# A change to a kernel

A Trainium2 kernel in Tile. Each change is traced through the code before it is run; then its result is given, and at the end why.

## The inputs

From the reference program:

~~~python
D_MODEL = 1024
BATCH = 1
SEQ = 512
DEPTH = 2
DEC_BATCH = 8
DEC_SEQ = 8
PAST_LEN = 4096
PAGE_SIZE = 128
D_RNN = D_MODEL
N_RNN_BLOCKS = 16
RNN_BLOCK = D_RNN // N_RNN_BLOCKS
CONV_A_WIDTH = 4
C_LRU = 8.0
D_SC = D_MODEL
CONV_B_WIDTH = 3
PROJ_COLS = D_RNN + 3 * D_SC + 2 * D_MODEL
N_KEYS = 128
N_EXPERTS = N_KEYS * N_KEYS
PEER_HEADS = 8
D_KEY = 256
D_KEY_HALF = D_KEY // 2
TOPK = 16
PEER_BLOCK = 128
EPS = 1e-6
kernel_name = "hybrid_rglru_shortconv_peer_step"
_drawn_inputs = setup_inputs
def setup_inputs(seed: int = 0) -> dict:
    key = jax.random.key(seed)
    ks = jax.random.split(key, 32)
    D = D_MODEL
    f32 = jnp.float32
    def nrm(k, shape, s):
        return jax.random.normal(k, shape, f32) * s
    a0 = jax.random.uniform(ks[18], (DEPTH, D_RNN), f32, 0.9, 0.999)
    a_base = a0 ** (1.0 / C_LRU)
    rg_lambda = jnp.log(a_base) - jnp.log1p(-a_base)
    return {
        'x_prompt': nrm(ks[0], (BATCH, SEQ, D), 1.0),
        'x_sample': nrm(ks[1], (DEC_BATCH, DEC_SEQ, D), 1.0),
        'c_prompt': nrm(ks[2], (BATCH, D), 1.0),
        'c_sample': nrm(ks[3], (DEC_BATCH, D), 1.0),
        'state_conv_a': nrm(ks[4], (DEPTH, DEC_BATCH, CONV_A_WIDTH - 1, D_RNN), 1.0),
        'state_h': nrm(ks[5], (DEPTH, DEC_BATCH, D_RNN), 0.5),
        'state_conv_b': nrm(ks[6], (DEPTH, DEC_BATCH, CONV_B_WIDTH - 1, D_SC), 1.0),
        'w_ada': nrm(ks[7], (DEPTH, D, 6 * D), 0.5 * D ** -0.5),
        'b_ada': nrm(ks[8], (DEPTH, 6 * D), 0.02),
        'norm1': 1.0 + nrm(ks[9], (DEPTH, D), 0.02),
        'norm2': 1.0 + nrm(ks[10], (DEPTH, D), 0.02),
        'w_in': nrm(ks[11], (DEPTH, D, PROJ_COLS), D ** -0.5),
        'conv_a_w': nrm(ks[12], (DEPTH, CONV_A_WIDTH, D_RNN), CONV_A_WIDTH ** -0.5),
        'conv_a_b': nrm(ks[13], (DEPTH, D_RNN), 0.02),
        'rg_w_a': nrm(ks[14], (DEPTH, N_RNN_BLOCKS, RNN_BLOCK, RNN_BLOCK), RNN_BLOCK ** -0.5),
        'rg_b_a': nrm(ks[15], (DEPTH, D_RNN), 0.02),
        'rg_w_x': nrm(ks[16], (DEPTH, N_RNN_BLOCKS, RNN_BLOCK, RNN_BLOCK), RNN_BLOCK ** -0.5),
        'rg_b_x': nrm(ks[17], (DEPTH, D_RNN), 0.02),
        'rg_lambda': rg_lambda,
        'conv_b_w': nrm(ks[19], (DEPTH, CONV_B_WIDTH, D_SC), CONV_B_WIDTH ** -0.5),
        'w_out': nrm(ks[20], (DEPTH, D, D), D ** -0.5),
        'peer_w_q': nrm(ks[21], (DEPTH, D, PEER_HEADS * D_KEY), D ** -0.5),
        'peer_sub_keys': nrm(ks[22], (DEPTH, PEER_HEADS, 2, N_KEYS, D_KEY_HALF), D_KEY_HALF ** -0.5),
        'peer_u': nrm(ks[23], (DEPTH, N_EXPERTS, D), D ** -0.5),
        'peer_v': nrm(ks[24], (DEPTH, N_EXPERTS, D), 0.5 * PEER_HEADS ** -0.5),
        'final_norm': 1.0 + nrm(ks[25], (D,), 0.02),
    }
def setup_inputs(seed=0):
    import zlib
    import numpy as np
    out = dict(_drawn_inputs(seed))
    spreads = {}
    factors = {'norm2': 5.873, 'rg_b_a': 8.0, 'rg_b_x': 6.534, 'final_norm': 2.788}
    for name, (base, spread) in spreads.items():
        noise = np.random.default_rng([zlib.crc32(name.encode()), seed]).standard_normal(out[name].shape)
        drawn = base * np.exp(spread * noise) if base else spread * noise
        out[name] = __import__('jax').numpy.asarray(drawn.astype(out[name].dtype))
    for name, factor in factors.items():
        out[name] = (out[name] * factor).astype(out[name].dtype)
    return out
~~~

## The kernel

This version passes the check below. Parts that the changes do not touch are left out, as marked.

~~~python
from contextlib import ExitStack
import numpy as np
import concourse.bass as bass
import concourse.tile as tile
from concourse import mybir
from concourse.masks import make_identity
from concourse._compat import with_exitstack
# ... lines 8 to 13 stand in the diff
ALU = mybir.AluOpType
AX = mybir.AxisListType
P = 128
L = 2
D = 1024
KT = D // P
NP = 512
SB, ST = 8, 8
NS = SB * ST
T = NP + NS
TH = T // 2
NSEQ = 1 + SB
NEXP = 16384
TD = 384
NT = TD // P
NG = (T - TD) // 64
NA = 96
GI = 8
# ... lines 32 to 37 stand in the diff
                rgwa, rgwx, bufa, h0, bufb, uT, utab, vtab, o_y, o_ca, o_h, o_cb):
    nc = tc.nc
    V, S, G, PE, SY = nc.vector, nc.scalar, nc.gpsimd, nc.tensor, nc.sync
    cp = ctx.enter_context(tc.tile_pool(name="cp", bufs=1))
    st = ctx.enter_context(tc.tile_pool(name="st", bufs=3))
    ps = ctx.enter_context(tc.tile_pool(name="ps", bufs=2, space=bass.MemoryType.PSUM))
    dr = ctx.enter_context(tc.tile_pool(name="dr", bufs=1, space=bass.MemoryType.DRAM))
    def big(name):
        return ps.tile([P, 2, 512], F32, tag="big", bufs=3, name=name)
    def small(name, shape=(P, 512)):
        return ps.tile(list(shape), F32, tag="small", bufs=2, name=name)
    x = cp.tile([P, KT, T], F32, name="x")
    cs = cp.tile([P, KT, NSEQ], F32, name="cs")
    SY.dma_start(cs, cT)
    for k in range(0, KT, 2):
        SY.dma_start(x[:, k:k + 2, :], xT[:, k:k + 2, :])
    ident = cp.tile([P, P], F32, name="ident")
    make_identity(nc, ident)
    eye2 = cp.tile([P, 64], F32, name="eye2")
    V.tensor_tensor(out=eye2, in0=ident[:, 0:64], in1=ident[:, 64:128], op=ALU.add)
    ones = cp.tile([P, P], F32, name="ones")
    G.memset(ones, 1.0 / D)
    eps = cp.tile([P, 1], F32, name="eps")
    G.memset(eps, EPS)
    iota = cp.tile([P, P], F32, name="iota")
# ... lines 63 to 76 stand in the diff
        SY.dma_start(raw, src)
        return raw
    def mm_tokens(out, hi, lo, xh, xl):
        for k in range(KT):
            w = slice(k * P, (k + 1) * P)
            for (a, b) in ((hi, xh), (hi, xl), (lo, xh)):
                for q in range(2):
                    PE.matmul(out[:, q, 0:TH], a[:, w], b[:, k, q * TH:(q + 1) * TH],
                              start=(k == 0 and a is hi and b is xh), stop=(k == KT - 1 and a is lo))
    def view2(ap):
        return ap.rearrange("p (q t) -> p q t", q=2)
    def load_vecs(l):
# ... lines 89 to 134 stand in the diff
            G.tensor_tensor(out=ts, in0=x[:, k, NP:T], in1=rs[:, NP:T], op=ALU.mult)
            t3 = ts.rearrange("p (b t) -> p b t", b=SB)
            G.tensor_tensor(out=t3, in0=t3, in1=A[:, k, 1:NSEQ].unsqueeze(2).to_broadcast([P, SB, ST]), op=ALU.mult)
# ... lines 138 to 147 stand in the diff
            mgl = mh.tile([P, KT, T], F32R, name="mgl")
            with tc.tile_pool(name=f"mx{l}", bufs=1) as mx:
                mixer_in(l, vt, mod, mx, mgh, mgl)
            g1 = mod[:, 2 * KT:3 * KT, :]
            for pr in range(KT // 2):
                raw = load_pair(wout[l, pr], f"wo{l}_{pr}")
                for u in range(2):
                    k = 2 * pr + u
                    hi, lo = split_blk(raw[:, u, :], f"wo{l}_{k}")
                    po = big(f"po{l}_{k}")
                    mm_tokens(po, hi, lo, mgh, mgl)
                    residual(mh, f"o{l}_{k}", k, po, g1)
    def residual(pool, nm, k, po, g):
        V.scalar_tensor_tensor(out=x[:, k, 0:TH], in0=po[:, 0, 0:TH], scalar=g[:, k, 0:1], in1=x[:, k, 0:TH],
                               op0=ALU.mult, op1=ALU.add)
        V.scalar_tensor_tensor(out=x[:, k, TH:NP], in0=po[:, 1, 0:NP - TH], scalar=g[:, k, 0:1],
                               in1=x[:, k, TH:NP], op0=ALU.mult, op1=ALU.add)
        tmp = pool.tile([P, NS], F32, tag="rsd", bufs=2, name=f"rsd{nm}")
        V.tensor_tensor(out=tmp.rearrange("p (b t) -> p b t", b=SB),
                        in0=po[:, 1, NP - TH:TH].rearrange("p (b t) -> p b t", b=SB),
                        in1=g[:, k, 1:NSEQ].unsqueeze(2).to_broadcast([P, SB, ST]), op=ALU.mult)
        V.tensor_tensor(out=x[:, k, NP:T], in0=x[:, k, NP:T], in1=tmp, op=ALU.add)
    def mixer_in(l, vt, mod, mx, mgh, mgl):
        hnh = mx.tile([P, KT, T], F32R, name="hnh")
        hnl = mx.tile([P, KT, T], F32R, name="hnl")
# ... lines 173 to 182 left out
        for t_, d_ in ((rga, rgwa), (rgx, rgwx)):
# ... lines 184 to 195 left out
        V.scalar_tensor_tensor(out=e, in0=lam, scalar=-1.0, in1=lam, op0=ALU.mult, op1=ALU.min)
        S.activation(e, e, AF.Exp)
        V.tensor_scalar(out=z, in0=e, scalar1=2.0, scalar2=None, op0=ALU.add)
        V.reciprocal(z, z)
        V.tensor_tensor(out=z, in0=z, in1=e, op=ALU.mult)
        V.tensor_tensor(out=z2, in0=z, in1=z, op=ALU.mult)
        V.memset(cc, 1.0 / 19.0)
        for n in (17, 15, 13, 11, 9, 7, 5, 3, 1):
            V.tensor_tensor(out=cc, in0=cc, in1=z2, op=ALU.mult)
            V.tensor_scalar(out=cc, in0=cc, scalar1=1.0 / n, scalar2=None, op0=ALU.add)
        V.tensor_tensor(out=cc, in0=cc, in1=z, op=ALU.mult)
        V.tensor_scalar(out=z, in0=lam, scalar1=-1.0, scalar2=0.0, op0=ALU.mult, op1=ALU.max)
# ... lines 208 to 214 stand in the diff
            blks = []
            for pr in range(3):
                raw = load_pair(win[l, 3 * c + pr], f"wi{l}_{c}_{pr}")
                blks += [raw[:, 0, :], raw[:, 1, :]]
            def proj(g):
                hi, lo = split_blk(blks[g], f"wi{l}_{c}_{g}")
# ... lines 221 to 226 stand in the diff
            xs = mx.tile([P, SB, ST + 3], F32, tag="xs", bufs=1, name=f"xs{l}_{c}")
            G.memset(xp[:, 0:3], 0.0)
            G.tensor_copy(xs[:, :, 0:3], ba[:, c])
            pa = proj(0)
            S.activation(xp[:, 3:3 + TH], pa[:, 0, 0:TH], AF.Copy)
            S.activation(xp[:, 3 + TH:3 + NP], pa[:, 1, 0:NP - TH], AF.Copy)
            S.activation(xs[:, :, 3:3 + ST], pa[:, 1, NP - TH:TH].rearrange("p (b t) -> p b t", b=SB), AF.Copy)
            G.tensor_copy(ca_o[:, c, 0, :], xp[:, NP:NP + 3])
            G.tensor_copy(ca_o[:, c, 1:NSEQ, :], xs[:, :, ST:ST + 3])
# ... lines 236 to 251 left out
            for (o, w, b) in ((r, rga, O_RBA), (gi, rgx, O_RBX)):
                for q in range(2):
                    pg = small(f"pg{l}_{c}_{b}_{q}")
# ... lines 255 to 278 left out
            up = mx.tile([P, NP + 2], F32, tag="up", bufs=1, name=f"up{l}_{c}")
            us = mx.tile([P, SB, ST + 2], F32, tag="us", bufs=1, name=f"us{l}_{c}")
# ... lines 281 to 303 left out
            V.tensor_tensor(out=view2(yb), in0=view2(yb), in1=pb[:, :, 0:TH], op=ALU.mult)
            V.tensor_tensor(out=yb, in0=yb, in1=sgb, op=ALU.mult)
            V.tensor_tensor(out=yb, in0=yb, in1=sga, op=ALU.add)
            S.activation(mgh[:, c, :], yb, AF.Copy)
            V.tensor_tensor(out=mgl[:, c, :], in0=yb, in1=mgh[:, c, :].bitcast(F32), op=ALU.subtract)
        SY.dma_start(o_ca[l], ca_o)
        SY.dma_start(o_h[l], h_o)
        SY.dma_start(o_cb[l], cb_o)
    def peer(l, vt, mod):
        g2 = mod[:, 5 * KT:6 * KT, :]
# ... lines 314 to 326 stand in the diff
                    w = slice(k * P, (k + 1) * P)
                    for (a, b) in ((hi, h2h), (hi, h2l), (lo, h2h)):
# ... lines 329 to 394 stand in the diff
        V.max(out=sv[:, 0:8], in_=sc)
        V.max_index(out=si[:, 0:8], in_max=sv[:, 0:8], in_values=sc)
        s2 = pool.tile([P, P], F32, tag="s2", bufs=2, name=f"s2{nm}")
# ... lines 398 to 406 stand in the diff
                        in1=sv4[:, :, 1, :].unsqueeze(2).to_broadcast([P, nh, 16, 16]), op=ALU.add)
        fv = pool.tile([P, nh, 16], F32, tag="fv", bufs=2, name=f"fv{nm}")
        fi = pool.tile([P, nh, 16], U32, tag="fi", bufs=2, name=f"fi{nm}")
        for h in range(nh):
            V.max(out=fv[:, h, 0:8], in_=cand[:, h, :])
            V.max_index(out=fi[:, h, 0:8], in_max=fv[:, h, 0:8], in_values=cand[:, h, :])
            c2 = pool.tile([P, 256], F32, tag="c2", bufs=2, name=f"c2{nm}_{h}")
            V.match_replace(out=c2, in_to_replace=fv[:, h, 0:8], in_values=cand[:, h, :], imm_value=NEG)
            V.max(out=fv[:, h, 8:16], in_=c2)
            V.max_index(out=fi[:, h, 8:16], in_max=fv[:, h, 8:16], in_values=c2)
        ex = pool.tile([P, nh, 16], F32, tag="ex", bufs=1, name=f"ex{nm}")
        sm = pool.tile([P, nh], F32, tag="sm", bufs=1, name=f"sm{nm}")
        V.tensor_tensor(out=ex, in0=fv, in1=fv[:, :, 0:1].to_broadcast([P, nh, 16]), op=ALU.subtract)
# ... lines 420 to 429 stand in the diff
            if a == 0:
                V.tensor_scalar(out=pi, in0=fi, scalar1=4, scalar2=None, op0=ALU.logical_shift_right)
            else:
                V.tensor_scalar(out=pi, in0=fi, scalar1=15, scalar2=None, op0=ALU.bitwise_and)
            V.tensor_copy(pf, pi)
            eq = pool.tile([P, n, 16], BF16, tag="eq", bufs=1, name=f"eq{nm}_{a}")
# ... lines 436 to 518 stand in the diff
            raw = load_pair(uT[l, pr], f"u{l}_{pr}")
# ... lines 520 to 535 stand in the diff
    def phase_b(l, pb, g2, gd, ad, u_mm, pump):
        pv = [big(f"pvo{l}_{t}") for t in range(NT)]
        order = list(range(NA, P, GI)) + list(range(0, NA, GI))
        nblk = 0
        for i0 in order:
            gt = pb.tile([P, NCH, GI, 16], F32, tag="gt", bufs=2, name=f"gt{l}_{i0}")
            for n in range(NCH):
                SY.dma_start(gt[:, n], gd[n][:, i0:i0 + GI, :])
            at = None
            if i0 < NA:
                at = pb.tile([P, GI, TD], F32, tag="at", bufs=2, name=f"at{l}_{i0}")
                for n in range(GI // 2):
                    SY.dma_start(at[:, 2 * n:2 * n + 2, :], ad[i0 // 2 + n])
            for pr in range(GI // 2):
                vraw = load_pair(vtab[l * NEXP + (i0 + 2 * pr) * P:l * NEXP + (i0 + 2 * pr + 2) * P, :]
                                 .rearrange("(a j) d -> j a d", a=2), f"v{l}_{i0}_{pr}")
                uraw = load_pair(uT[l, i0 // 2 + pr], f"ub{l}_{i0}_{pr}") if at is None else None
# ... lines 553 to 565 stand in the diff
                    V.tensor_tensor(out=w.rearrange("p (n t) -> p n t", t=16),
                                    in0=act.rearrange("p (n t) -> p n t", t=16), in1=gt[:, :, i - i0, :], op=ALU.mult)
                    S.activation(wh, w, AF.Copy)
                    V.tensor_tensor(out=wl, in0=w, in1=wh.bitcast(F32), op=ALU.subtract)
                    for t in range(NT):
                        tk = slice(t * P, (t + 1) * P)
                        for (a, b) in ((wh, vh), (wh, vl), (wl, vh)):
                            for q in range(2):
                                PE.matmul(pv[t][:, q, :], a[:, tk], b[:, q * 512:(q + 1) * 512],
# ... lines 575 to 581 stand in the diff
            S.activation(yt.rearrange("p (q n) -> p q n", q=2), pv[t], AF.Copy)
            for q in range(2):
                pt = small(f"pyt{l}_{t}_{q}")
                for kk in range(4):
                    k = 4 * q + kk
                    PE.transpose(pt[:, kk * P:(kk + 1) * P], yt[:, k * P:(k + 1) * P], ident)
                for kk in range(4):
                    k = 4 * q + kk
# ... lines 590 to 598 stand in the diff
        rs = rstd_of(fp, "f")
        for k in range(KT):
            y = fp.tile([P, T], F32, tag="y", bufs=3, name=f"y{k}")
            V.scalar_tensor_tensor(out=y, in0=x[:, k, :], scalar=fn[:, k:k + 1], in1=rs, op0=ALU.mult, op1=ALU.mult)
            SY.dma_start(o_y[:, k, :], y)
# ... lines 604 to 607 left out
def _layout(i):
# ... lines 609 to 615 left out
    def pm(v, lead=()):
# ... lines 617 to 640 left out
def kernel(**inputs):
# ... lines 642 to 645 left out
    for name, a in _layout(inputs).items():
        arrays[f"in_{name}_dram"] = a
        args.append(nc.dram_tensor(f"in_{name}_dram", a.shape, mybir.dt.from_np(a.dtype), kind="ExternalInput").ap())
    for n, shape in enumerate(_OUTS):
        args.append(nc.dram_tensor(f"out_{n}_dram", shape, F32, kind="ExternalOutput").ap())
# ... lines 651 to 661 left out
~~~

## The check

Each version is built for the chip and then run in the instruction-level simulator with its race detector on. The run must end, and the outputs must be finite and agree with the reference within bounds. A version can fail by a data race, a semaphore race, a deadlock, NaN or inf, wrong values, a read of memory that it has not written, or a refusal by the build. The simulator fills memory that was never written with NaN and refuses most reads of bytes that still belong to an earlier tile. Tile gives a tile its slot at its first write; tiles of one tag take their slots in the order in which the code first writes them, while other ready work may be reordered; a deadlock over slots is found when the kernel is built. The race detector takes semaphore waits and drains, with what follows from them, as order. Queue order serves between TensorE's matmuls and transposes, except in the row-tile case below; on another engine it does not order a compute instruction's write after an earlier compute instruction's read, whatever the distance. It also counts as data races, when nothing orders them, two engines on one PSUM bank and 32-partition quadrant, reads included; two matmuls from different row tiles of one tiling mode into one bank and quadrant; and two Pool instructions in which different Q7 cores both read or both write the same 16 partitions, the cores being counted from each operand's start partition. A wait on an engine's compute instruction covers its earlier compute instructions. Most reads of SBUF or PSUM bytes last written under another tensor's name are refused, padding included.

## Change 1, to the kernel above

~~~diff
--- before.py
+++ after.py
@@ -8,6 +8,7 @@
 F32 = mybir.dt.float32
 F32R = mybir.dt.float32r
 BF16 = mybir.dt.bfloat16
+F16 = mybir.dt.float16
 I32 = mybir.dt.int32
 U32 = mybir.dt.uint32
 AF = mybir.ActivationFunctionType
@@ -32,6 +33,11 @@
 NCH = TD // 16
 EPS = 1e-6
 NEG = -3.0e38
+GS = 16384.0
+ROWS = 5
+SHARE_A, SHARE_B = 0.4, 0.3
+BP = (1, 1)
+QPUMP, APUMP, BPUMP = 16, 4, 3
 O_BADA, O_N1, O_N2, O_CAB, O_RBA, O_RBX, O_LAM, O_CAW, O_CBW, NV = 0, 48, 56, 64, 72, 80, 88, 96, 128, 152
 @with_exitstack
 def hybrid_step(ctx: ExitStack, tc: tile.TileContext, xT, cT, wada, vecs, fnorm, win, wout, wq, subk,
@@ -63,14 +69,24 @@
     G.iota(iota, pattern=[[1, P]], base=0, channel_multiplier=0, allow_small_or_imprecise_dtypes=True)
     io16 = cp.tile([P, 16], BF16, name="io16")
     V.tensor_copy(io16, iota[:, 0:16])
+    chl = cp.tile([P, KT, 2 * NSEQ], F32R, name="chl")
+    S.activation(chl[:, :, 0:NSEQ], cs, AF.Copy)
+    V.tensor_tensor(out=chl[:, :, NSEQ:2 * NSEQ], in0=cs, in1=chl[:, :, 0:NSEQ].bitcast(F32), op=ALU.subtract)
+    sel = cp.tile([2 * NSEQ, NSEQ], F32, name="sel")
+    V.tensor_tensor(out=sel, in0=ident[0:2 * NSEQ, 0:NSEQ], in1=ident[0:2 * NSEQ, NSEQ:2 * NSEQ], op=ALU.add)
     fn = cp.tile([P, KT], F32, name="fn")
     SY.dma_start(fn, fnorm)
-    lo_turn = [0]
-    def split_blk(raw, nm):
+    turn = [0.0]
+    def split_blk(raw, nm, pool_share=0.0):
         hi = st.tile([P, D], F32R, tag="hi", name=f"hi_{nm}")
         lo = st.tile([P, D], F32R, tag="lo", name=f"lo_{nm}")
         S.activation(hi, raw, AF.Copy)
-        V.tensor_tensor(out=lo, in0=raw, in1=hi.bitcast(F32), op=ALU.subtract)
+        turn[0] += pool_share
+        e = V
+        if turn[0] >= 1.0:
+            turn[0] -= 1.0
+            e = G
+        e.tensor_tensor(out=lo, in0=raw, in1=hi.bitcast(F32), op=ALU.subtract)
         return hi, lo
     def load_pair(src, nm):
         raw = st.tile([P, 2, D], F32, tag="raw", bufs=3, name=f"raw_{nm}")
@@ -89,46 +105,58 @@
         vt = cp.tile([P, NV], F32, tag="vecs", bufs=2, name=f"vecs{l}")
         SY.dma_start(vt, vecs[l])
         return vt
-    def ada(l, vt):
-        mod = cp.tile([P, 48, NSEQ], F32, tag="mod", bufs=2, name=f"mod{l}")
-        for ch in range(24):
+    mods = {}
+    def ada(l, vt, chunks):
+        if l not in mods:
+            mods[l] = cp.tile([P, 48, NSEQ], F32, tag="mod", bufs=2, name=f"mod{l}")
+        mod = mods[l]
+        for ch in chunks:
             raw = load_pair(wada[l, ch], f"ada{l}_{ch}")
-            wv = raw.rearrange("p a b -> p (a b)").rearrange("p (k n) -> p k n", k=KT)
+            hl = [split_blk(raw[:, u, :], f"ada{l}_{ch}_{u}", 0.34) for u in range(2)]
             pm = small(f"pm{l}_{ch}")
             for k in range(KT):
-                PE.matmul(pm[0:NSEQ, 0:256], cs[:, k, :], wv[:, k, :], start=(k == 0), stop=(k == KT - 1))
-            ms = cp.tile([NSEQ, 256], F32, tag="ms", bufs=2, name=f"ms{l}_{ch}")
-            S.activation(ms, pm[0:NSEQ, 0:256], AF.Copy)
+                hi, lo = hl[k // 4]
+                w = slice((k % 4) * 256, (k % 4 + 1) * 256)
+                for z in (hi, lo):
+                    PE.matmul(pm[0:2 * NSEQ, 0:256], chl[:, k, :], z[:, w], start=(k == 0 and z is hi),
+                              stop=(k == KT - 1 and z is lo))
+            ms = cp.tile([2 * NSEQ, 256], F32, tag="ms", bufs=2, name=f"ms{l}_{ch}")
+            S.activation(ms, pm[0:2 * NSEQ, 0:256], AF.Copy)
             pt = small(f"pt{l}_{ch}")
             for q in range(2):
-                PE.transpose(pt[:, q * 16:q * 16 + NSEQ], ms[:, q * P:(q + 1) * P], ident[0:NSEQ, 0:NSEQ])
+                PE.matmul(pt[:, q * 16:q * 16 + NSEQ], ms[:, q * P:(q + 1) * P], sel, start=True, stop=True)
             V.tensor_tensor(out=mod[:, 2 * ch:2 * ch + 2, :],
                             in0=pt[:, 0:32].rearrange("p (q s) -> p q s", q=2)[:, :, 0:NSEQ],
                             in1=vt[:, O_BADA + 2 * ch:O_BADA + 2 * ch + 2].unsqueeze(2).to_broadcast([P, 2, NSEQ]),
                             op=ALU.add)
         return mod
-    def rstd_of(pool, nm):
+    def rstd_of(pool, nm, tag=None):
+        def row(t_, bufs, n_):
+            if tag is None:
+                return pool.tile([P, T], F32, tag=t_, bufs=bufs, name=n_)
+            return pool.tile([P, T], F32, tag=tag[0], bufs=tag[1], name=n_)
         pv = big(f"pv{nm}")
         for k in range(KT):
-            sq = pool.tile([P, T], F32, tag="sq", bufs=2, name=f"sq{nm}_{k}")
+            sq = row("sq", 2, f"sq{nm}_{k}")
             S.activation(sq, x[:, k, :], AF.Square)
             for q in range(2):
                 PE.matmul(pv[:, q, 0:TH], ones, sq[:, q * TH:(q + 1) * TH], start=(k == 0), stop=(k == KT - 1))
-        sd = pool.tile([P, T], F32, tag="sd", bufs=1, name=f"sd{nm}")
-        rs = pool.tile([P, T], F32, tag="rs", bufs=1, name=f"rs{nm}")
+        sd = row("sd", 1, f"sd{nm}")
+        rs = row("rs", 1, f"rs{nm}")
         for q in range(2):
             S.activation(sd[:, q * TH:(q + 1) * TH], pv[:, q, 0:TH], AF.Sqrt, bias=eps[:, 0:1])
             V.reciprocal(rs[:, q * TH:(q + 1) * TH], sd[:, q * TH:(q + 1) * TH])
         return rs
-    def norm_mod(pool, mod, nrm, part, nm, xh, xl, keep=None):
+    def norm_mod(pool, mod, nrm, part, nm, put, tag=None):
         A = pool.tile([P, KT, NSEQ], F32, tag="A", bufs=1, name=f"A{nm}")
         sc = mod[:, (part + 1) * KT:(part + 2) * KT, :]
         V.scalar_tensor_tensor(out=A, in0=sc, scalar=1.0, in1=nrm.unsqueeze(2).to_broadcast([P, KT, NSEQ]),
                                op0=ALU.add, op1=ALU.mult)
         B = mod[:, part * KT:(part + 1) * KT, :]
-        rs = rstd_of(pool, nm)
+        rs = rstd_of(pool, nm, tag)
         for k in range(KT):
-            tmp = pool.tile([P, T], F32, tag="nt", bufs=2, name=f"nt{nm}_{k}")
+            tag_ = tag or ("nt", 2)
+            tmp = pool.tile([P, T], F32, tag=tag_[0], bufs=tag_[1], name=f"nt{nm}_{k}")
             V.scalar_tensor_tensor(out=tmp[:, 0:NP], in0=x[:, k, 0:NP], scalar=A[:, k, 0:1], in1=rs[:, 0:NP],
                                    op0=ALU.mult, op1=ALU.mult)
             ts = pool.tile([P, NS], F32, tag="nts", bufs=2, name=f"nts{nm}_{k}")
@@ -138,10 +166,7 @@
             G.tensor_tensor(out=tmp[:, NP:T].rearrange("p (b t) -> p b t", b=SB), in0=t3,
                             in1=B[:, k, 1:NSEQ].unsqueeze(2).to_broadcast([P, SB, ST]), op=ALU.add)
             S.activation(tmp[:, 0:NP], tmp[:, 0:NP], AF.Identity, bias=B[:, k, 0:1])
-            S.activation(xh[:, k, :], tmp, AF.Copy)
-            V.tensor_tensor(out=xl[:, k, :], in0=tmp, in1=xh[:, k, :].bitcast(F32), op=ALU.subtract)
-            if keep is not None:
-                G.tensor_copy(keep[:, k, :], tmp[:, TD:T])
+            put(k, tmp)
     def mixer(l, vt, mod):
         with tc.tile_pool(name=f"mh{l}", bufs=1) as mh:
             mgh = mh.tile([P, KT, T], F32R, name="mgh")
@@ -208,7 +233,10 @@
         V.scalar_tensor_tensor(out=cc, in0=cc, scalar=2.0, in1=z, op0=ALU.mult, op1=ALU.add)
         V.tensor_scalar(out=cn, in0=cc, scalar1=-8.0, scalar2=None, op0=ALU.mult)
         V.tensor_scalar(out=chf, in0=cc, scalar1=4.0, scalar2=None, op0=ALU.mult)
-        norm_mod(mx, mod, vt[:, O_N1:O_N1 + KT], 0, f"a{l}", hnh, hnl)
+        def put(k, tmp):
+            S.activation(hnh[:, k, :], tmp, AF.Copy)
+            V.tensor_tensor(out=hnl[:, k, :], in0=tmp, in1=hnh[:, k, :].bitcast(F32), op=ALU.subtract)
+        norm_mod(mx, mod, vt[:, O_N1:O_N1 + KT], 0, f"a{l}", put)
         def work(c, nm, bufs=1):
             return mx.tile([P, T], F32, tag=nm, bufs=bufs, name=f"{nm}{l}_{c}")
         for c in range(KT):
@@ -221,6 +249,9 @@
                 o = big(f"pj{l}_{c}_{g}")
                 mm_tokens(o, hi, lo, hnh, hnl)
                 return o
+            if l == 0:
+                ada(0, vt, range(8 + 2 * c, 10 + 2 * c))
+                ada(1, vts[1], range(3 * c, 3 * c + 3))
             def v(off, n=1):
                 return vt[:, off + c * n:off + (c + 1) * n]
             xp = mx.tile([P, NP + 3], F32, tag="xp", bufs=1, name=f"xp{l}_{c}")
@@ -314,13 +345,19 @@
         gd = [dr.tile([P, P, 16], F32, name=f"gd{l}_{n}") for n in range(NCH)]
         ad = [dr.tile([P, 2, TD], F32, name=f"ad{l}_{n}") for n in range(NA // 2)]
         with tc.tile_pool(name=f"pg{l}", bufs=1) as pg:
-            h2h = pg.tile([P, KT, T], F32R, name="h2h")
-            h2l = pg.tile([P, KT, T], F32R, name="h2l")
-            gidx = [pg.tile([P, 64], I32, name=f"gidx{g}") for g in range(NG)]
-            gate = [pg.tile([P, 64], F32, name=f"gate{g}") for g in range(NG)]
-            keep = pg.tile([P, KT, T - TD], F32, name="keep")
-            with tc.tile_pool(name=f"pn{l}", bufs=1) as pn:
-                norm_mod(pn, mod, vt[:, O_N2:O_N2 + KT], 3, f"b{l}", h2h, h2l, keep=keep)
+            h2h = pg.tile([P, KT, TD], F32R, name="h2h")
+            h2l = pg.tile([P, KT, TD], F32R, name="h2l")
+            gidx = pg.tile([P, NG, 4, 16], I32, name="gidx")
+            gate = pg.tile([P, NG, 4, 16], F32, name="gate")
+            dot = pg.tile([P, NG, 4, 16], F32, name="dot")
+            xt = {}
+            gtasks = []
+            gpos = [0]
+            def pump(n):
+                while n > 0 and gpos[0] < len(gtasks):
+                    gtasks[gpos[0]]()
+                    gpos[0] += 1
+                    n -= 1
             def u_mm(i, hi, lo):
                 pu = small(f"pu{l}_{i}")
                 for k in range(KT):
@@ -329,66 +366,58 @@
                         PE.matmul(pu[:, 0:TD], a[:, w], b[:, k, 0:TD],
                                   start=(k == 0 and a is hi and b is h2h), stop=(k == KT - 1 and a is lo))
                 return pu
-            def gather_tasks(g):
-                xt = pg.tile([P, D], F32, tag="xt", bufs=1, name=f"xt{l}_{g}")
-                dot = pg.tile([P, 64], F32, tag="dot", bufs=2, name=f"dot{l}_{g}")
-                acc = pg.tile([P, D], F32, tag="acc", bufs=1, name=f"acc{l}_{g}")
-                def rows():
-                    for q in range(2):
-                        pt = small(f"pxt{l}_{g}_{q}")
-                        for kk in range(4):
-                            k = 4 * q + kk
-                            dup = pg.tile([P, 2, 64], F32, tag="dup", bufs=2, name=f"dup{l}_{g}_{k}")
-                            G.tensor_copy(dup, keep[:, k, g * 64:(g + 1) * 64].unsqueeze(1).to_broadcast([P, 2, 64]))
-                            PE.transpose(pt[:, kk * P:(kk + 1) * P], dup.rearrange("p a b -> p (a b)"), ident)
-                        S.activation(xt[:, q * 512:(q + 1) * 512], pt, AF.Copy)
-                def udot(s):
-                    ur = pg.tile([P, D], F32, tag="rows", bufs=4, name=f"ur{l}_{g}_{s}")
-                    G.indirect_dma_start(out=ur, out_offset=None, in_=utab,
-                                         in_offset=bass.IndirectOffsetOnAxis(ap=gidx[g][:, s:s + 1], axis=0))
-                    V.tensor_tensor_reduce(out=ur, in0=ur, in1=xt, scale=1.0, scalar=0.0, op0=ALU.mult, op1=ALU.add,
-                                           accum_out=dot[:, s:s + 1])
-                def weigh():
-                    S.activation(dot, dot, AF.Gelu)
-                    V.tensor_tensor(out=dot, in0=dot, in1=gate[g], op=ALU.mult)
-                def vsum(s):
-                    vr = pg.tile([P, D], F32, tag="rows", bufs=4, name=f"vr{l}_{g}_{s}")
-                    G.indirect_dma_start(out=vr, out_offset=None, in_=vtab,
-                                         in_offset=bass.IndirectOffsetOnAxis(ap=gidx[g][:, s:s + 1], axis=0))
-                    if s == 0:
-                        V.tensor_scalar(out=acc, in0=vr, scalar1=dot[:, 0:1], scalar2=None, op0=ALU.mult)
-                    else:
-                        V.scalar_tensor_tensor(out=acc, in0=vr, scalar=dot[:, s:s + 1], in1=acc,
+            def rows_of(tab, nm, off):
+                rt = pg.tile([P, D], F32, tag="rows", bufs=ROWS, name=f"{nm}{l}_{off[0]}_{off[1]}_{off[2]}")
+                g, h, k = off
+                G.indirect_dma_start(out=rt, out_offset=None, in_=tab,
+                                     in_offset=bass.IndirectOffsetOnAxis(ap=gidx[:, g, h, k:k + 1], axis=0))
+                return rt
+            def udot(g, h, k):
+                ur = rows_of(utab, "ur", (g, h, k))
+                V.tensor_tensor_reduce(out=ur, in0=ur, in1=xt[g], scale=1.0, scalar=0.0, op0=ALU.mult, op1=ALU.add,
+                                       accum_out=dot[:, g, h, k:k + 1])
+            def weigh():
+                S.activation(dot, dot, AF.Gelu)
+                V.tensor_tensor(out=dot.rearrange("p g h k -> p (g h k)"), in0=dot.rearrange("p g h k -> p (g h k)"),
+                                in1=gate.rearrange("p g h k -> p (g h k)"), op=ALU.mult)
+            acc = {}
+            def vsum(g, h, k):
+                vr = rows_of(vtab, "vr", (g, h, k))
+                w = dot[:, g, h, k:k + 1]
+                if h == 0 and k == 0:
+                    acc[g] = pg.tile([P, D], F32, tag="xt", bufs=NG, name=f"acc{l}_{g}")
+                    V.tensor_scalar(out=acc[g], in0=vr, scalar1=w, scalar2=None, op0=ALU.mult)
+                else:
+                    V.scalar_tensor_tensor(out=acc[g], in0=vr, scalar=w, in1=acc[g], op0=ALU.mult, op1=ALU.add)
+            def finish(g):
+                pf = small(f"pf{l}_{g}")
+                for k in range(KT):
+                    PE.matmul(pf[:, k * 64:(k + 1) * 64], acc[g][:, k * P:(k + 1) * P], eye2, start=True, stop=True)
+                c0 = TD + g * 64
+                if c0 < NP:
+                    for k in range(KT):
+                        V.scalar_tensor_tensor(out=x[:, k, c0:c0 + 64], in0=pf[:, k * 64:(k + 1) * 64],
+                                               scalar=g2[:, k, 0:1], in1=x[:, k, c0:c0 + 64],
                                                op0=ALU.mult, op1=ALU.add)
-                def finish():
-                    pf = small(f"pf{l}_{g}")
-                    for k in range(KT):
-                        PE.matmul(pf[:, k * 64:(k + 1) * 64], acc[:, k * P:(k + 1) * P], eye2, start=True, stop=True)
-                    c0 = TD + g * 64
-                    if c0 < NP:
-                        for k in range(KT):
-                            V.scalar_tensor_tensor(out=x[:, k, c0:c0 + 64], in0=pf[:, k * 64:(k + 1) * 64],
-                                                   scalar=g2[:, k, 0:1], in1=x[:, k, c0:c0 + 64],
-                                                   op0=ALU.mult, op1=ALU.add)
-                    else:
-                        tmp = pg.tile([P, KT, SB, ST], F32, tag="fin", bufs=1, name=f"fin{l}_{g}")
-                        V.tensor_tensor(out=tmp, in0=pf.rearrange("p (k b t) -> p k b t", k=KT, b=SB),
-                                        in1=g2[:, :, 1:NSEQ].unsqueeze(3).to_broadcast([P, KT, SB, ST]), op=ALU.mult)
-                        V.tensor_tensor(out=x[:, :, NP:T], in0=x[:, :, NP:T],
-                                        in1=tmp.rearrange("p k b t -> p k (b t)"), op=ALU.add)
-                return ([rows] + [lambda s=s: udot(s) for s in range(64)] + [weigh]
-                        + [lambda s=s: vsum(s) for s in range(64)] + [finish])
-            gtasks = []
-            for g in range(NG):
-                gtasks += gather_tasks(g)
-            gpos = [0]
-            def pump(n):
-                while n > 0 and gpos[0] < len(gtasks):
-                    gtasks[gpos[0]]()
-                    gpos[0] += 1
-                    n -= 1
+                else:
+                    tmp = pg.tile([P, KT, SB, ST], F32, tag="fin", bufs=1, name=f"fin{l}_{g}")
+                    V.tensor_tensor(out=tmp, in0=pf.rearrange("p (k b t) -> p k b t", k=KT, b=SB),
+                                    in1=g2[:, :, 1:NSEQ].unsqueeze(3).to_broadcast([P, KT, SB, ST]), op=ALU.mult)
+                    V.tensor_tensor(out=x[:, :, NP:T], in0=x[:, :, NP:T],
+                                    in1=tmp.rearrange("p k b t -> p k (b t)"), op=ALU.add)
+            def after_u():
+                gtasks.append(weigh)
+                for g in range(NG):
+                    gtasks.extend([lambda g=g, h=h, k=k: vsum(g, h, k) for h in range(4) for k in range(16)])
+                    gtasks.append(lambda g=g: finish(g))
             with tc.tile_pool(name=f"pa{l}", bufs=1) as pa:
-                phase_a(l, pa, h2h, h2l, gidx, gate, gd, ad, u_mm, pump)
+                svd = [pa.tile([P, 16, 16], F32, name=f"svd{t}") for t in range(NT)]
+                sid = [pa.tile([P, 16, 16], U32, name=f"sid{t}") for t in range(NT)]
+                with tc.tile_pool(name=f"pq{l}", bufs=1) as pq:
+                    queries(l, vt, mod, pg, pq, h2h, h2l, svd, sid, gidx, gate, xt, udot, gtasks, pump)
+                after_u()
+                with tc.tile_pool(name=f"pr{l}", bufs=1) as pr:
+                    phase_a(l, pr, svd, sid, gd, ad, u_mm, pump)
             with tc.tile_pool(name=f"pb{l}", bufs=1) as pb:
                 phase_b(l, pb, g2, gd, ad, u_mm, pump)
     def topk_half(pool, sv, si, sc, nm):
@@ -398,9 +427,8 @@
         V.match_replace(out=s2, in_to_replace=sv[:, 0:8], in_values=sc, imm_value=NEG)
         V.max(out=sv[:, 8:16], in_=s2)
         V.max_index(out=si[:, 8:16], in_max=sv[:, 8:16], in_values=s2)
-    def combine(pool, sv, si, nh, nm, gate, ii, jj):
+    def combine(pool, sv4, si4, nh, nm, gate, ii, jj, gscale=None):
         n = nh * 16
-        sv4 = sv.rearrange("p (h a) k -> p h a k", a=2)
         cand = pool.tile([P, nh, 256], F32, tag="cand", bufs=1, name=f"cand{nm}")
         V.tensor_tensor(out=cand.rearrange("p h (a b) -> p h a b", a=16),
                         in0=sv4[:, :, 0, :].unsqueeze(3).to_broadcast([P, nh, 16, 16]),
@@ -420,10 +448,11 @@
         S.activation(ex, ex, AF.Exp)
         V.tensor_reduce(out=sm, in_=ex, axis=AX.X, op=ALU.add)
         V.reciprocal(sm, sm)
+        if gscale is not None:
+            V.tensor_scalar(out=sm, in0=sm, scalar1=gscale, scalar2=None, op0=ALU.mult)
         V.tensor_tensor(out=gate, in0=ex, in1=sm.unsqueeze(2).to_broadcast([P, nh, 16]), op=ALU.mult)
-        sif = pool.tile([P, 2 * nh, 16], BF16, tag="sif", bufs=1, name=f"sif{nm}")
-        V.tensor_copy(sif, si)
-        sif4 = sif.rearrange("p (h a) k -> p h a k", a=2)
+        sif = pool.tile([P, nh, 2, 16], BF16, tag="sif", bufs=1, name=f"sif{nm}")
+        V.tensor_copy(sif, si4)
         for a, dst in ((0, ii), (1, jj)):
             pi = pool.tile([P, nh, 16], U32, tag="pi", bufs=1, name=f"pi{nm}_{a}")
             pf = pool.tile([P, nh, 16], BF16, tag="pf", bufs=1, name=f"pf{nm}_{a}")
@@ -436,83 +465,116 @@
             V.tensor_tensor(out=eq, in0=pf.rearrange("p h k -> p (h k)").unsqueeze(2).to_broadcast([P, n, 16]),
                             in1=io16.unsqueeze(1).to_broadcast([P, n, 16]), op=ALU.is_equal)
             eq4 = eq.rearrange("p (h k) b -> p h k b", h=nh)
-            V.tensor_tensor(out=eq4, in0=eq4, in1=sif4[:, :, a, :].unsqueeze(2).to_broadcast([P, nh, 16, 16]),
+            V.tensor_tensor(out=eq4, in0=eq4, in1=sif[:, :, a, :].unsqueeze(2).to_broadcast([P, nh, 16, 16]),
                             op=ALU.mult)
             V.tensor_reduce(out=dst, in_=eq, axis=AX.X, op=ALU.add)
-    def phase_a(l, pa, h2h, h2l, gidx, gate, gd, ad, u_mm, pump):
-        svd = [pa.tile([P, 16, 16], F32, name=f"svd{t}") for t in range(NT)]
-        sid = [pa.tile([P, 16, 16], U32, name=f"sid{t}") for t in range(NT)]
-        svg = [pa.tile([P, 8, 16], F32, name=f"svg{g}") for g in range(NG)]
-        sig = [pa.tile([P, 8, 16], U32, name=f"sig{g}") for g in range(NG)]
-        with tc.tile_pool(name=f"pq{l}", bufs=1) as pq:
-            sk = pq.tile([P, 16, P], F32, name="sk")
-            SY.dma_start(sk, subk[l])
-            for m in range(8):
-                raw = load_pair(wq[l, m], f"wq{l}_{m}")
-                pd = big(f"pd{l}_{m}")
-                pgs = small(f"pgs{l}_{m}")
-                for u in range(2):
-                    hp = m + 8 * u
-                    hi, lo = split_blk(raw[:, u, :], f"wq{l}_{hp}")
-                    pqs = big(f"pq{l}_{hp}")
-                    mm_tokens(pqs, hi, lo, h2h, h2l)
-                    qt = pq.tile([P, T], F32, tag="qt", bufs=2, name=f"qt{l}_{hp}")
-                    S.activation(view2(qt), pqs[:, :, 0:TH], AF.Copy)
-                    for t in range(NT):
-                        PE.matmul(pd[:, u, t * P:(t + 1) * P], qt[:, t * P:(t + 1) * P], sk[:, hp, :], start=True, stop=True)
-                    for g in range(NG):
-                        PE.matmul(pgs[u * 64:(u + 1) * 64, g * P:(g + 1) * P], qt[:, TD + g * 64:TD + (g + 1) * 64],
-                                  sk[:, hp, :], start=True, stop=True)
-                sd = pq.tile([P, 2, TD], F32, tag="sd", bufs=1, name=f"sd{l}_{m}")
-                sg = pq.tile([P, NG * P], F32, tag="sg", bufs=1, name=f"sg{l}_{m}")
-                S.activation(sg, pgs[:, 0:NG * P], AF.Copy)
-                S.activation(sd, pd[:, :, 0:TD], AF.Copy)
+    def queries(l, vt, mod, pg, pq, h2h, h2l, svd, sid, gidx, gate, xt, udot, gtasks, pump):
+        qbh = pq.tile([P, KT, TH], F32R, name="qbh")
+        qbl = pq.tile([P, KT, TH], F32R, name="qbl")
+        keep = pq.tile([P, KT, T - TD], F32, name="keep")
+        svg = pq.tile([P, NG, 8, 16], F32, name="svg")
+        sig = pq.tile([P, NG, 8, 16], U32, name="sig")
+        sk = pq.tile([P, 16, P], F32, name="sk")
+        SY.dma_start(sk, subk[l])
+        def put(k, tmp):
+            S.activation(h2h[:, k, :], tmp[:, 0:TD], AF.Copy)
+            V.tensor_tensor(out=h2l[:, k, :], in0=tmp[:, 0:TD], in1=h2h[:, k, :].bitcast(F32), op=ALU.subtract)
+            S.activation(qbh[:, k, :], tmp[:, TH:T], AF.Copy)
+            V.tensor_tensor(out=qbl[:, k, :], in0=tmp[:, TH:T], in1=qbh[:, k, :].bitcast(F32), op=ALU.subtract)
+            G.tensor_copy(keep[:, k, :], tmp[:, TD:T])
+        norm_mod(pg, mod, vt[:, O_N2:O_N2 + KT], 3, f"b{l}", put, ("rows", ROWS))
+        def token_rows():
+            for g in range(NG):
+                xt[g] = pg.tile([P, D], F32, tag="xt", bufs=NG, name=f"xt{l}_{g}")
+                for q in range(2):
+                    pt = small(f"pxt{l}_{g}_{q}")
+                    for kk in range(4):
+                        k = 4 * q + kk
+                        dup = pq.tile([P, 2, 64], F32, tag="dup", bufs=2, name=f"dup{l}_{g}_{k}")
+                        G.tensor_copy(dup, keep[:, k, g * 64:(g + 1) * 64].unsqueeze(1).to_broadcast([P, 2, 64]))
+                        PE.transpose(pt[:, kk * P:(kk + 1) * P], dup.rearrange("p a b -> p (a b)"), ident)
+                    S.activation(xt[g][:, q * 512:(q + 1) * 512], pt, AF.Copy)
+        for m in range(8):
+            raw = load_pair(wq[l, m], f"wq{l}_{m}")
+            pd = big(f"pd{l}_{m}")
+            pgs = small(f"pgs{l}_{m}")
+            for u in range(2):
+                hp = m + 8 * u
+                hi, lo = split_blk(raw[:, u, :], f"wq{l}_{hp}", 0.5)
+                pqs = big(f"pq{l}_{hp}")
+                for k in range(KT):
+                    w = slice(k * P, (k + 1) * P)
+                    for (a, b0, b1) in ((hi, h2h, qbh), (hi, h2l, qbl), (lo, h2h, qbh)):
+                        f = dict(start=(k == 0 and a is hi and b0 is h2h), stop=(k == KT - 1 and a is lo))
+                        PE.matmul(pqs[:, 0, 0:TH], a[:, w], b0[:, k, 0:TH], **f)
+                        PE.matmul(pqs[:, 1, 0:TH], a[:, w], b1[:, k, :], **f)
+                qt = pq.tile([P, T], F32, tag="qt", bufs=2, name=f"qt{l}_{hp}")
+                S.activation(view2(qt), pqs[:, :, 0:TH], AF.Copy)
                 for g in range(NG):
-                    topk_half(pq, svg[g][:, m, :], sig[g][:, m, :], sg[:, g * P:(g + 1) * P], f"g{l}_{m}_{g}")
-                for u in range(2):
-                    for t in range(NT):
-                        topk_half(pq, svd[t][:, m + 8 * u, :], sid[t][:, m + 8 * u, :], sd[:, u, t * P:(t + 1) * P],
-                                  f"d{l}_{m}_{u}_{t}")
-        with tc.tile_pool(name=f"pr{l}", bufs=1) as pr_:
-            phase_a2(l, pr_, svd, sid, svg, sig, h2h, h2l, gidx, gate, gd, ad, u_mm, pump)
-    def phase_a2(l, pa, svd, sid, svg, sig, h2h, h2l, gidx, gate, gd, ad, u_mm, pump):
-        tasks = []
-        def group_combine(g):
-            ii = pa.tile([P, 64], F32, tag="ii", bufs=1, name=f"iig{l}_{g}")
-            jj = pa.tile([P, 64], F32, tag="jj", bufs=1, name=f"jjg{l}_{g}")
-            combine(pa, svg[g], sig[g], 4, f"g{l}_{g}", gate[g].rearrange("p (h k) -> p h k", h=4), ii, jj)
-            V.scalar_tensor_tensor(out=jj, in0=ii, scalar=float(P), in1=jj, op0=ALU.mult, op1=ALU.add)
-            V.tensor_scalar(out=gidx[g], in0=jj, scalar1=float(l * NEXP), scalar2=None, op0=ALU.add)
+                    PE.matmul(pgs[u * 64:(u + 1) * 64, g * P:(g + 1) * P], qt[:, TD + g * 64:TD + (g + 1) * 64],
+                              sk[:, hp, :], start=True, stop=True)
+                for t in range(NT):
+                    PE.matmul(pd[:, u, t * P:(t + 1) * P], qt[:, t * P:(t + 1) * P], sk[:, hp, :], start=True, stop=True)
+            sd = pq.tile([P, 2, TD], F32, tag="sd", bufs=2, name=f"sd{l}_{m}")
+            sg = pq.tile([P, NG * P], F32, tag="sg", bufs=2, name=f"sg{l}_{m}")
+            S.activation(sg, pgs[:, 0:NG * P], AF.Copy)
+            S.activation(sd, pd[:, :, 0:TD], AF.Copy)
+            for g in range(NG):
+                topk_half(pq, svg[:, g, m, :], sig[:, g, m, :], sg[:, g * P:(g + 1) * P], f"g{l}_{m}_{g}")
+            if m == 0:
+                token_rows()
+            if m % 2:
+                h = m // 2
+                ii = pq.tile([P, NG, 16], F32, tag="ii", bufs=1, name=f"iig{l}_{h}")
+                jj = pq.tile([P, NG, 16], F32, tag="jj", bufs=1, name=f"jjg{l}_{h}")
+                combine(pq, svg[:, :, m - 1:m + 1, :], sig[:, :, m - 1:m + 1, :], NG, f"g{l}_{h}", gate[:, :, h, :], ii, jj)
+                V.scalar_tensor_tensor(out=jj, in0=ii, scalar=float(P), in1=jj, op0=ALU.mult, op1=ALU.add)
+                V.tensor_scalar(out=gidx[:, :, h, :], in0=jj, scalar1=float(l * NEXP), scalar2=None, op0=ALU.add)
+                gtasks.extend([lambda g=g, h=h, k=k: udot(g, h, k) for g in range(NG) for k in range(16)])
+                pump(QPUMP)
+            for u in range(2):
+                for t in range(NT):
+                    topk_half(pq, svd[t][:, m + 8 * u, :], sid[t][:, m + 8 * u, :], sd[:, u, t * P:(t + 1) * P],
+                              f"d{l}_{m}_{u}_{t}")
+    def phase_a(l, pa, svd, sid, gd, ad, u_mm, pump):
         ijg = {}
         def dense_combine(t):
             ii = pa.tile([P, P], F32, tag="ii", bufs=1, name=f"iid{l}_{t}")
             jj = pa.tile([P, P], F32, tag="jj", bufs=1, name=f"jjd{l}_{t}")
             gg = pa.tile([P, P], F32, tag="gg", bufs=1, name=f"ggd{l}_{t}")
-            combine(pa, svd[t], sid[t], 8, f"d{l}_{t}", gg.rearrange("p (h k) -> p h k", h=8), ii, jj)
+            gh = pa.tile([P, P], F16, tag="gh", bufs=1, name=f"ghd{l}_{t}")
+            gl = pa.tile([P, P], F32, tag="gl", bufs=1, name=f"gld{l}_{t}")
+            combine(pa, svd[t].rearrange("p (h a) k -> p h a k", a=2), sid[t].rearrange("p (h a) k -> p h a k", a=2),
+                    8, f"d{l}_{t}", gg.rearrange("p (h k) -> p h k", h=8), ii, jj, gscale=GS)
+            V.tensor_copy(gh, gg)
+            V.tensor_tensor(out=gl, in0=gg, in1=gh, op=ALU.subtract)
             pt = small(f"ptd{l}_{t}")
-            for n, s_ in enumerate((ii, jj, gg)):
+            for n, s_ in enumerate((ii, jj, gg, gl)):
                 PE.transpose(pt[:, n * P:(n + 1) * P], s_, ident)
-            ijg[t] = pa.tile([P, 3, P], F32, tag="ijg", bufs=2, name=f"ijg{l}_{t}")
-            S.activation(ijg[t].rearrange("p a b -> p (a b)"), pt[:, 0:3 * P], AF.Copy)
+            ijg[t] = pa.tile([P, 4, P], F32, tag="ijg", bufs=2, name=f"ijg{l}_{t}")
+            S.activation(ijg[t].rearrange("p a b -> p (a b)"), pt, AF.Copy)
         def gate_piece(t, ch):
             stg = pa.tile([P, P, 16], F32, tag="stg", bufs=2, name=f"stg{l}_{t}_{ch}")
             for half in range(2):
                 pgm = big(f"pgm{l}_{t}_{ch}_{half}")
                 for n in range(8):
                     c = ch * 16 + half * 8 + n
-                    B = pa.tile([P, P], F32, tag="B", bufs=4, name=f"B{l}_{t}_{c}")
-                    A = pa.tile([P, P], F32, tag="A", bufs=4, name=f"A{l}_{t}_{c}")
-                    V.tensor_scalar(out=B, in0=iota, scalar1=ijg[t][:, 1, c:c + 1], scalar2=None, op0=ALU.is_equal)
-                    V.tensor_scalar(out=A, in0=iota, scalar1=ijg[t][:, 0, c:c + 1], scalar2=ijg[t][:, 2, c:c + 1],
-                                    op0=ALU.is_equal, op1=ALU.mult)
-                    PE.matmul(pgm[:, n // 4, (n % 4) * P:(n % 4 + 1) * P], B, A, start=True, stop=True)
+                    B = pa.tile([P, P], F16, tag="B", bufs=6, name=f"B{l}_{t}_{c}")
+                    A = pa.tile([P, 2, P], F16, tag="A", bufs=6, name=f"A{l}_{t}_{c}")
+                    (G if c % BP[1] < BP[0] else V).tensor_scalar(
+                        out=B, in0=iota, scalar1=ijg[t][:, 1, c:c + 1], scalar2=None, op0=ALU.is_equal)
+                    o = pgm[:, n // 4, (n % 4) * P:(n % 4 + 1) * P]
+                    for z in range(2):
+                        V.tensor_scalar(out=A[:, z, :], in0=iota, scalar1=ijg[t][:, 0, c:c + 1],
+                                        scalar2=ijg[t][:, 2 + z, c:c + 1], op0=ALU.is_equal, op1=ALU.mult)
+                        PE.matmul(o, B, A[:, z, :], start=(z == 0), stop=(z == 1))
                 S.activation(stg[:, :, half * 8:half * 8 + 8].rearrange("p i t -> p t i"),
-                             pgm.rearrange("p q (t i) -> p (q t) i", i=P), AF.Copy)
+                             pgm.rearrange("p q (t i) -> p (q t) i", i=P), AF.Copy, scale=1.0 / GS)
             SY.dma_start(gd[t * 8 + ch], stg)
-        tasks += [(25.0, lambda g=g: group_combine(g)) for g in range(NG)]
+        tasks = []
         for t in range(NT):
-            tasks.append((45.0, lambda t=t: dense_combine(t)))
-            tasks += [(6.0, lambda t=t, ch=ch: gate_piece(t, ch)) for ch in range(8)]
+            tasks.append((34.0, lambda t=t: dense_combine(t)))
+            tasks += [(9.0, lambda t=t, ch=ch: gate_piece(t, ch)) for ch in range(8)]
         total = sum(c for c, _ in tasks)
         ti, done = 0, 0.0
         for pr in range(NA // 2):
@@ -520,16 +582,15 @@
             ao = pa.tile([P, 2, TD], F32, tag="ao", bufs=2, name=f"ao{l}_{pr}")
             for u in range(2):
                 i = 2 * pr + u
-                hi, lo = split_blk(raw[:, u, :], f"u{l}_{i}")
+                hi, lo = split_blk(raw[:, u, :], f"u{l}_{i}", SHARE_A)
                 pu = u_mm(i, hi, lo)
                 S.activation(ao[:, u, :], pu[:, 0:TD], AF.Gelu)
             SY.dma_start(ad[pr], ao)
-            while ti < len(tasks) and done <= total * (pr + 1) / (NA // 2 * 0.9):
+            while ti < len(tasks) and done <= total * (pr + 1) / (NA // 2 * 0.92):
                 done += tasks[ti][0]
                 tasks[ti][1]()
                 ti += 1
-            if ti >= NG:
-                pump(2)
+            pump(APUMP)
         while ti < len(tasks):
             tasks[ti][1]()
             ti += 1
@@ -553,13 +614,13 @@
                 for u in range(2):
                     i = i0 + 2 * pr + u
                     if at is None:
-                        hi, lo = split_blk(uraw[:, u, :], f"ub{l}_{i}")
+                        hi, lo = split_blk(uraw[:, u, :], f"ub{l}_{i}", SHARE_B)
                         pu = u_mm(i, hi, lo)
                         act = pb.tile([P, TD], F32, tag="act", bufs=2, name=f"act{l}_{i}")
                         S.activation(act, pu[:, 0:TD], AF.Gelu)
                     else:
                         act = at[:, i - i0, :]
-                    vh, vl = split_blk(vraw[:, u, :], f"v{l}_{i}")
+                    vh, vl = split_blk(vraw[:, u, :], f"v{l}_{i}", SHARE_B)
                     w = pb.tile([P, TD], F32, tag="w", bufs=2, name=f"w{l}_{i}")
                     wh = pb.tile([P, TD], F32R, tag="wh", bufs=2, name=f"wh{l}_{i}")
                     wl = pb.tile([P, TD], F32R, tag="wl", bufs=2, name=f"wl{l}_{i}")
@@ -575,7 +636,7 @@
                                           start=(nblk == 0 and a is wh and b is vh),
                                           stop=(nblk == P - 1 and a is wl))
                     nblk += 1
-                    pump(3)
+                    pump(BPUMP)
         pump(1 << 20)
         for t in range(NT):
             yt = pb.tile([P, D], F32, tag="at", bufs=2, name=f"yt{l}_{t}")
@@ -590,9 +651,10 @@
                     V.scalar_tensor_tensor(out=x[:, k, t * P:(t + 1) * P], in0=pt[:, kk * P:(kk + 1) * P],
                                            scalar=g2[:, k, 0:1], in1=x[:, k, t * P:(t + 1) * P],
                                            op0=ALU.mult, op1=ALU.add)
+    vts = [load_vecs(l) for l in range(L)]
     for l in range(L):
-        vt = load_vecs(l)
-        mod = ada(l, vt)
+        vt = vts[l]
+        mod = ada(l, vt, range(8)) if l == 0 else mods[l]
         mixer(l, vt, mod)
         peer(l, vt, mod)
     with tc.tile_pool(name="fp", bufs=1) as fp:
~~~

### Trace

1. Hunks in order.
 - Constants: `F16`, `GS`, `ROWS = 5`, shares, pump counts.
 - `chl` [128,8,18] F32R, `sel` [18,9] and `split_blk` with `pool_share`, which sends some `lo` subtractions to Pool.
 - `ada(l, vt, chunks)`: tags "raw", "hi", "lo", "small", "ms".
 - `rstd_of`/`norm_mod`: optional shared tag, `put` callback.
 - `mixer_in`: local `put`, and two `ada` calls inside the channel loop.
 - `peer`: h2h/h2l cut to TD columns, one `gidx`/`gate`/`dot`, tags "rows" (5) and "xt" (3), task list.
 - `combine`: 4-D views, `gscale`.
 - `queries` replaces the first half of `phase_a`; `gate_piece` uses fp16 with hi and lo gate.
 - Pump counts, `vts`, and `ada` of 8 chunks before layer 0.

2. `chl`: `S.activation(chl[:, :, 0:NSEQ], cs, AF.Copy)` writes the high half, and Vector writes the residue into columns 9 to 17. The matmul `PE.matmul(pm[0:2 * NSEQ, 0:256], chl[:, k, :], z[:, w], ...)` gives 18 rows by 256 columns. Rows 0-8 hold the high-part product and rows 9-17 the residue product. `sel` has ones at (s,s) and (9+s,s), so the multiplication by `sel` sums both. Is `w` right? `raw[:, u, :]` holds 1024 columns, that is four k of 256; k=5 gives `hl[1]`, columns 256:512. It matches the old view `(k n)`. The two `sel` matmuls with `start=True` write disjoint columns of one bank and neither accumulates later, so clearing the bits harms nothing.

3. Pool share. `e.tensor_tensor(out=lo, in0=raw, in1=hi.bitcast(F32), ...)` has only SBUF operands; the Trainium skill's page "PSUM — Partial Sum Buffer" forbids GpSimd only PSUM operands. Each operand starts at partition 0, so each Q7 core stays on its own 16 partitions. Legal.

4. Which modulation columns exist when read? Chunks 0 to 7 fill columns 0:16, being shift and scale for part 0. `norm_mod(..., 0, ...)` reads `mod[:, 8:16]` and `mod[:, 0:8]`: written. Loop c=0 adds chunks 8,9 for layer 0 and 0,1,2 for layer 1; c=4 adds 16,17 and 12,13,14; c=7 adds 22,23 and 21,22,23. All 24 chunks of both layers exist after the loop, and `g1` columns 16:24 are read after `mixer_in`. The values are in order.

5. Slots of those new calls. Can `ada` obtain a "raw" slot at its new place? `load_pair` says `tag="raw", bufs=3`, and the change leaves that alone. For c=0, l=0 the code order is:
 - `for pr in range(3): raw = load_pair(win[l, 3 * c + pr], ...)` creates wi0_0_0, wi0_0_1, wi0_0_2 and puts their halves into `blks`.
 - `def proj(g)` only defines the function.
 - `if l == 0: ada(0, vt, range(8, 10))` starts with `load_pair(wada[0, 8], ...)`, a fourth "raw" tile.
 - Only afterwards does `pa = proj(0)` run `split_blk(blks[0], ...)`, the first read of wi0_0_0.
 The eight earlier `ada` tiles have all their readers before this point and give back their slots. The three wi tiles then hold all three slots. The DMA into raw_ada0_8 therefore needs wi0_0_0 released, and that needs the hi and lo instructions of `blks[0]` and `blks[1]` finished.

6. Could the scheduler lift the proj splits over the `ada` ones? Other ready work may move, so the question turns on tag "hi". In `split_blk` each block makes `hi = st.tile([P, D], F32R, tag="hi", ...)`, first written by `S.activation(hi, raw, AF.Copy)`. In code order hi_ada0_8_0 and hi_ada0_8_1 come before hi_wi0_0_0. Tiles of one tag receive their first writes in code order, so hi_wi0_0_0 cannot be written before hi_ada0_8_0. The cycle is:
 - hi_ada0_8_0 needs raw_ada0_8 loaded;
 - raw_ada0_8 needs the slot of a wi tile;
 - the oldest wi tile needs the splits of `blks[0]` and `blks[1]`;
 - hi_wi0_0_0 must come after hi_ada0_8_0.
 The other two wi tiles offer no way out: `blks[2]` to `blks[5]` are split after `blks[0]`, or, whatever order the unseen proj calls take, still after the `ada` lines, since `proj` is first called below them. Tag "lo" adds the same constraint. No reader of a wi tile precedes the `ada` call in the printed code, and the tail of the loop before it contains only the loads. The wait closes on itself on every schedule.

7. Did the earlier version have this shape? There `ada` ran before the mixer, with no held "raw" tile, and the six proj calls followed the three loads directly. So three buffers were just enough there, and the inserted fourth request is what exceeds them.

8. Does a build refusal come earlier, through space? PSUM: "big" 3 times 2 banks plus "small" 2 is 8 banks. SBUF in `queries`, bytes per partition:
 - cp: x 18432, mod 3456, ms 2048, vecs 1216, the rest about 2816, together about 27968.
 - st: 24576+12288+12288 = 49152.
 - pg: h2h/h2l 24576, three index tiles 2304, rows 20480, xt 12288, A 288, nts 512, fin 2048, together 62496.
 - svd and sid: 6144.
 - pq: about 60224.
 The sum is about 205984 against about 212,800, so about 6,800 remain. It fits on printed lines. The mixer grows only by `chl` and `sel`, about 0.6 KiB; its other tiles are partly unprinted.

9. Remaining places. In `rstd_of` with tag "rows", `rs` stays live while `tmp` tiles take the four other slots: no cycle. `acc[g]` takes an "xt" slot after all udots of that group, since `after_u` appends `weigh` and vsum behind them. `xt` is filled at m == 0, and the first pump is at m == 1. Query halves: `TH:T` from `qbh`, `0:TH` from `h2h`, with TH=288 below TD=384: consistent. fp16 gate: at most 16384 after scaling, below fp16's range, then `scale=1.0 / GS`; indices up to 127 are exact. `pt` with four transposes fills exactly 512 columns.

10. Weighing. The slot cycle of steps 5 and 6 is met during scheduling, before the simulator runs, and no schedule that keeps first-write order within a tag avoids it. Nothing else printed fails sooner; the residual doubt is an unprinted mixer space total. The forecast is a deadlock over the "raw" slots, found by the build in the first channel of layer 0's mixer.

Verdict before the run: it deadlocks (chance of passing: 4 in 100).

### Result

The version deadlocked.

~~~text
DeadlockException: Deadlock detected!
Tile xp0_1_1278 (needed by I-1280, InstMemset from kernel.py::259) is waiting for a slot of tag 'xp' of pool 'mx0' (bufs=1); all of that tag's slots are held by xp0_0_712.
Tile up0_1_1491 (needed by I-1493, InstMemset from kernel.py::312) is waiting for a slot of tag 'up' of pool 'mx0' (bufs=1); all of that tag's slots are held by up0_0_925.
Tile xs0_1_1279 (needed by I-1281, InstTensorCopy from kernel.py::260) is waiting for a slot of tag 'xs' of pool 'mx0' (bufs=1); all of that tag's slots are held by xs0_0_713.
Tile us0_1_1492 (needed by I-1494, InstTensorCopy from kernel.py::313) is waiting for a slot of tag 'us' of pool 'mx0' (bufs=1); all of that tag's slots are held by us0_0_926.
Tile raw_ada0_8_546 (needed by I-547, InstDMACopy from kernel.py::93) is waiting for a slot of tag 'raw' of pool 'st' (bufs=3); all of that tag's slots are held by raw_wi0_0_0_540, raw_wi0_0_1_542, raw_wi0_0_2_544.
If the tiles on a line above must be live at the same time, raise bufs= for their tag or give some of them another tag.
  line 713, in kernel: with tile.TileContext(nc) as tc:
~~~

## Trying a fix

Steps 5 and 6 found this: `raw_ada0_8` waits on tag 'raw' (bufs=3), held by `raw_wi0_0_0` to `raw_wi0_0_2`. The 'xp', 'up', 'xs' and 'us' lines are stalled followers. Calling `ada` before the three loads keeps every chunk and needs no fourth buffer.

~~~diff
--- before.py
+++ after.py
@@ -241,4 +241,7 @@
             return mx.tile([P, T], F32, tag=nm, bufs=bufs, name=f"{nm}{l}_{c}")
         for c in range(KT):
+            if l == 0:
+                ada(0, vt, range(8 + 2 * c, 10 + 2 * c))
+                ada(1, vts[1], range(3 * c, 3 * c + 3))
             blks = []
             for pr in range(3):
@@ -250,7 +253,4 @@
                 mm_tokens(o, hi, lo, hnh, hnl)
                 return o
-            if l == 0:
-                ada(0, vt, range(8 + 2 * c, 10 + 2 * c))
-                ada(1, vts[1], range(3 * c, 3 * c + 3))
             def v(off, n=1):
                 return vt[:, off + c * n:off + (c + 1) * n]
~~~

Each `ada` raw tile is now split before the next raw tile is requested, and the three wi loads are followed directly by their own splits, as in the passing version. Chunk order stays the same, and no tile grows. The remaining risk is a fault that the deadlock hid, such as a race in the new Pool or fp16 gate work. A pass is likely. Chance of passing: 83 in 100.

The patched version passed the check.

The run confirms that the moved `ada` calls remove the deadlock, and that no hidden race or wrong value follows; the patched version was not run on a chip. The patch cures the fault and keeps all 24 chunks per layer. It gives up only the early request of the three `win` pairs, which now stand behind five `ada` loads in layer 0.

## Why change 1 failed

The rule is Tile's: tiles of one tag are first written in code order, and a slot is free only after the last use of the tile that holds it. It closes the cycle through tag "hi"; that link comes from the code, since the message does not name "hi".

On a chip. The build stops while the instructions are being ordered, so no program exists and nothing reaches a chip.

The trace in hindsight. Steps 5 and 6 decided it and hold. Step 6 leans on left-out lines only for the later `proj` calls, and its argument works for any order of them, since all stand below the `ada` lines. Step 7 rightly blames the inserted request, but its "just enough" is not shown: three buffers give each of the three loads a slot, and whether fewer would have served depends on the order of the left-out `proj` calls. The pass of the patched version also settles the mixer space that step 8 left open, as it keeps the same pools and tiles. It bears out the sharing of "rows" and "xt" that step 9 accepted.

To carry over. When a call that loads through a shared tag is inserted between loads of that tag and their last readers, count the tiles still held against `bufs`. If no slot is left, check whether a reader of the held tiles must wait for the inserted call, for instance because it first-writes another tag behind that call's tiles.
